# A change to a kernel

A Trainium2 kernel in raw Bass. Each change is traced through the code before it is run; then its result is given, and at the end why.

## The inputs

From the reference program:

~~~python
D_MODEL = 1024
BATCH = 1
SEQ = 512
DEPTH = 2
MLA_HEADS = 8
MLA_NOPE = 64
MLA_ROPE = 32
MLA_V = 64
Q_LORA = 256
KV_LORA = 256
DIFF_HEADS = 4
DIFF_D = 64
D_FF = 4 * D_MODEL
MLA_WIDTH = MLA_HEADS * MLA_V
DIFF_WIDTH = DIFF_HEADS * 2 * DIFF_D
D_MIX = MLA_WIDTH + DIFF_WIDTH
OFF_CQ = 0
OFF_CKV = OFF_CQ + Q_LORA
OFF_KR = OFF_CKV + KV_LORA
OFF_DQ = OFF_KR + MLA_ROPE
OFF_DK = OFF_DQ + DIFF_HEADS * 2 * DIFF_D
OFF_DV = OFF_DK + DIFF_HEADS * 2 * DIFF_D
P_IN = OFF_DV + DIFF_HEADS * 2 * DIFF_D
Q_BLOCK = 128
ROPE_THETA = 10000.0
EPS = 1e-6
SUBLN_EPS = 1e-5
kernel_name = "hybrid_mla_diffattn_alibi_encoder"
_drawn_inputs = setup_inputs
def setup_inputs(seed: int = 0) -> dict:
    key = jax.random.key(seed)
    ks = jax.random.split(key, 18)
    f32 = jnp.float32
    L = DEPTH
    def w(k, shape, fan_in):
        return jax.random.normal(k, shape, f32) * (fan_in ** -0.5)
    def gain(k, shape):
        return 1.0 + 0.01 * jax.random.normal(k, shape, f32)
    return {
        "x": jax.random.normal(ks[0], (BATCH, SEQ, D_MODEL), f32),
        "w_in": w(ks[1], (L, D_MODEL, P_IN), D_MODEL),
        "g_mix": gain(ks[2], (L, D_MODEL)),
        "g_q": gain(ks[3], (L, Q_LORA)),
        "g_kv": gain(ks[4], (L, KV_LORA)),
        "w_uq": w(ks[5], (L, Q_LORA, MLA_HEADS * (MLA_NOPE + MLA_ROPE)), Q_LORA),
        "w_ukv": w(ks[6], (L, KV_LORA, MLA_HEADS * (MLA_NOPE + MLA_V)), KV_LORA),
        "lam_q1": 0.1 * jax.random.normal(ks[7], (L, DIFF_D), f32),
        "lam_k1": 0.1 * jax.random.normal(ks[8], (L, DIFF_D), f32),
        "lam_q2": 0.1 * jax.random.normal(ks[9], (L, DIFF_D), f32),
        "lam_k2": 0.1 * jax.random.normal(ks[10], (L, DIFF_D), f32),
        "g_sub": gain(ks[11], (L, 2 * DIFF_D)),
        "w_out": w(ks[12], (L, D_MIX, D_MODEL), D_MIX),
        "g_mlp": gain(ks[13], (L, D_MODEL)),
        "w_up": w(ks[14], (L, D_MODEL, D_FF), D_MODEL),
        "w_down": w(ks[15], (L, D_FF, D_MODEL), D_FF),
        "g_final": gain(ks[16], (D_MODEL,)),
    }
def setup_inputs(seed=0):
    import zlib
    import numpy as np
    out = dict(_drawn_inputs(seed))
    spreads = {}
    factors = {'g_mix': 5.301,
     'g_q': 8.0,
     'g_kv': 8.0,
     'lam_q2': 4.606,
     'g_sub': 26.975,
     'g_mlp': 5.051,
     'g_final': 32.244}
    for name, (base, spread) in spreads.items():
        noise = np.random.default_rng([zlib.crc32(name.encode()), seed]).standard_normal(out[name].shape)
        drawn = base * np.exp(spread * noise) if base else spread * noise
        out[name] = __import__('jax').numpy.asarray(drawn.astype(out[name].dtype))
    for name, factor in factors.items():
        out[name] = (out[name] * factor).astype(out[name].dtype)
    return out
~~~

## The kernel

This version passes the check below. Parts that the changes do not touch are left out, as marked.

~~~python
import math
from contextlib import ExitStack
import concourse.bass as bass
from concourse import mybir
F32 = mybir.dt.float32
F32R = mybir.dt.float32r
ALU = mybir.AluOpType
ACT = mybir.ActivationFunctionType
AX_X = mybir.AxisListType.X
P = 128
SEQ, D_MODEL, DEPTH = 512, 1024, 2
KD = D_MODEL // P
TT = SEQ // P
MLA_HEADS, NOPE, ROPE, MLA_V = 8, 64, 32, 64
LORA = 256
KC = LORA // P
DIFF_HEADS, DIFF_D = 4, 64
D_FF = 4 * D_MODEL
QK = NOPE + ROPE
DIFF_W = DIFF_HEADS * 2 * DIFF_D
OFF_CQ, OFF_CKV, OFF_KR = 0, LORA, 2 * LORA
OFF_DQ = OFF_KR + ROPE
OFF_DK = OFF_DQ + DIFF_W
OFF_DV = OFF_DK + DIFF_W
P_IN = OFF_DV + DIFF_W
EPS, SUBLN_EPS = 1e-6, 1e-5
ROPE_THETA = 10000.0
FC = 4
CHUNKS = D_FF // (FC * P)
BLK = 1024
# ... lines 31 to 36 left out
G_MIX, G_MLP = 0, DEPTH * KD
# ... lines 38 to 40 left out
G_SUB = G_KV + DEPTH * KC
G_ROWS = G_SUB + DEPTH
# ... lines 43 to 46 left out
LATENT_USES = ["cq0", "cq1", "ckv0", "ckv1", "kr"]
HEAD_USES = [f"{d}{g}" for g in range(DIFF_HEADS) for d in ("dk", "dq")]
# ... lines 49 to 54 left out
        for use in (f"dk{g}", f"dq{g}"):
# ... lines 56 to 58 left out
    for use, n in (("q0", 9), ("kp0", 11), ("v0", 12), ("v1", 13), ("q1", 15), ("v2", 16), ("v3", 18)):
# ... lines 60 to 79 left out
HALVES = list(range(KD // 2, KD)) + list(range(KD // 2))
# ... lines 81 to 90 left out
USES = EARLY_USES + OUTM_USES + MLP_USES
USE = {u: k for k, u in enumerate(USES)}
BANK = {}
# ... lines 94 to 96 left out
        BANK[u] = banks[k % len(banks)]
NTH = {}
BANK_USES = [0] * 4
# ... lines 100 to 102 left out
MISC = ["mix_c", "mix_b", "q_c", "q_b", "kv_c", "kv_b"]
# ... lines 104 to 106 left out
MISC_AT = {m: k for k, m in enumerate(MISC)}
BLOCKS = [(u, 0) for u in LATENT_USES] + [("dv", b) for b in range(TT)] + [(u, 0) for u in HEAD_USES]
# ... lines 109 to 112 left out
BLOCK_AT = {b: k for k, b in enumerate(BLOCKS)}
NBLK = len(BLOCKS)
STAGES = 2
RING = 4
SLOTS = RING + 1
OUTD_AT, OUTM_AT = BLOCK_AT[("outd", 0)], BLOCK_AT[("outm", 2)]
SLOT = [b % RING if b < OUTD_AT else
# ... lines 120 to 122 left out
STAGE = [b % STAGES for b in range(NBLK)]
assert (NBLK - OUTM_AT) % RING == 0
assert SLOT[BLOCK_AT[("ukv", 0)]] == RING - 1
def previous(b, slots=SLOT):
    before = [a for a in range(b) if slots[a] == slots[b]]
    if before:
        return before[-1]
    return max(a for a in range(NBLK) if slots[a] == slots[b]) - NBLK
CHAIN = 3
def trunk(nc, x, w_in, g_mix, g_q, g_kv, w_uq, w_ukv, lam_q1, lam_k1, lam_q2, lam_k2,
# ... lines 133 to 141 left out
    u_hi = place("u_hi", [P, KD, SEQ], F32R)
# ... lines 143 to 157 left out
    xin = place("xin", [P, TT, D_MODEL], F32, region)
# ... lines 159 to 162 left out
    stage = place("stage", [P, STAGES, BLK], F32)
    w_at = at_byte[0]
    w_hi = place("w_hi", [P, SLOTS, BLK], F32R)
# ... lines 166 to 179 left out
    ident = place("ident", [P, P], F32)
# ... lines 181 to 185 left out
    g_rows = place("g_rows", [P, P], F32, region + 16 * kb)
    g_cols = place("g_cols", [P, G_ROWS], F32)
    gsl = place("gsl", [P, DEPTH], F32)
    lam_r = place("lam_r", [4, 2, DIFF_D], F32, region + 17 * kb)
    lam_s = place("lam_s", [4, 4], F32)
    lam_b = place("lam_b", [P, DEPTH], F32)
    nmx = place("nmx", [P, 6], F32)
    rsum = place("rsum", [P, 6], F32)
    coefs = place("coefs", [P, 6], F32)
    tabq = consts[:, C_TABQ:C_TABQ + SEQ]
    tabk = consts[:, C_TABK:C_TABK + SEQ]
    sign = consts[0:4, C_SIGN:C_SIGN + DEPTH]
# ... lines 198 to 203 stand in the diff
            sem = ctx.enter_context(nc.semaphore(name))
            per_layer[id(sem)] = per
            counters.append(sem)
            return sem
        def once(name):
            return ctx.enter_context(nc.semaphore(name))
        stage_full = [once(f"stage_full{s}") for s in range(STAGES)]
        w_hi_made, w_lo_made = counter("w_hi_made", NBLK), counter("w_lo_made", NBLK)
        proj_done = counter("proj_done", len(USES))
        bank_free = [counter(f"bank{b}_free", BANK_USES[b]) for b in range(4)]
        misc_done, misc_free = counter("misc_done", len(MISC)), counter("misc_free", len(MISC))
        u_hi_made, u_lo_made = counter("u_hi_made", 2 * KD), counter("u_lo_made", 2 * KD)
        sq_ready, ss_acc = counter("sq_ready", 2 * KD + 2 * KC), counter("ss_acc", 2 * KD + 2 * KC)
# ... lines 217 to 222 left out
        v_hi_made, k_hi_made = counter("v_hi_made", TT), counter("k_hi_made", MLA_HEADS)
        q_hi_made, q_lo_made = (counter(n, MLA_HEADS) for n in ("q_hi_made", "q_lo_made"))
        sc_done, sc_free = (counter(n, 2 * DSTEPS + MSTEPS) for n in ("sc_done", "sc_free"))
        mx_ready, e_ready = counter("mx_ready", MSTEPS), counter("e_ready", 2 * DSTEPS)
        coef_ready, t1_ready, w_ready = counter("coef_ready", STEPS), counter("t1_ready", DSTEPS), counter("w_ready", DSTEPS)
        p_ready = counter("p_ready", MSTEPS)
        tr_done, pt_hi_made, pt_lo_made = (counter(n, STEPS) for n in ("tr_done", "pt_hi_made", "pt_lo_made"))
        o_half = counter("o_half", MLA_HEADS)
        o_hi_made, o_lo_made = counter("o_hi_made", KD), counter("o_lo_made", KD)
        hid_f, hid_hi_made, hid_lo_made = (counter(n, CHUNKS * FC) for n in ("hid_f", "hid_hi_made", "hid_lo_made"))
        chain_done = counter("chain_done", CHAIN)
# ... lines 234 to 239 stand in the diff
            return (l + 1) * per_layer[id(sem)] + k
        def freed(use):
            return bank_free[BANK[use]]
        def read_out(l, use):
            return freed(use), val(freed(use), l, NTH[use] + 1)
        def taken(l, use):
            return freed(use), val(freed(use), l, NTH[use])
        def stream_ready(l, j):
            return read_out(l - 1, f"down{CHUNKS - 1}_{j}")
        def block_used(l, b):
            if b < 0:
                l, b = l - 1, b + NBLK
            name, i = BLOCKS[b]
            if name == "dv":
                return dv_done, val(dv_done, l, i + 1)
            use = name
            if name in ("uq", "ukv"):
                use = LAST_Q
            elif name in ("outd", "outm"):
                use = f"{name}{2 * i + 1}"
            elif name.startswith("up"):
                use = f"{name}_{i}"
            elif name.startswith("down"):
                use = f"{name}_{2 * i + 1}"
            return proj_done, val(proj_done, l, USE[use] + 1)
        def staged(l, b):
            s = STAGE[b]
            return stage_full[s], (l * STAGE.count(s) + STAGE[:b].count(s) + 1) * 16
# ... lines 268 to 281 left out
        def u_low(k):
            return u_lo[:, (k + KD // 2) % KD, :]
        def layers(eng):
            return range(DEPTH)
        def cols(tile, base, l, per=1):
            return tile[:, bass.ds(l * per + base, 1)]
        def block_parts(b):
# ... lines 289 to 294 left out
            if name == "uq":
                hi = lambda t, s: t[:, s, :].rearrange("p (h c) -> p h c", h=MLA_HEADS)
                st = lambda s: stage[:, s, 0:MLA_HEADS * QK].rearrange("p (h c) -> p h c", h=MLA_HEADS)
                half = ROPE // 2
                return hi, st, [(0, 0, QK), (QK, NOPE + half, half), (QK + half, NOPE, half)]
            if name == "ukv":
                hi = lambda t, s: t[:, s, :].rearrange("p (a h c) -> p h a c", a=2, h=MLA_HEADS)
                st = lambda s: stage[:, s, :].rearrange("p (h a c) -> p h a c", a=2, h=MLA_HEADS)
                return hi, st, [(0, 0, 2)]
            hi = lambda t, s: t[:, s:s + 1, :]
            st = lambda s: stage[:, s:s + 1, :]
            return hi, st, [(0, 0, BLK)]
# ... lines 307 to 353 stand in the diff
                sp.dma_start(out[0, tt * P:(tt + 1) * P, :], yout[:, tt, :]).then_inc(y_out, 16)
            sp.wait_ge(y_out, 16 * TT)
        @block.gpsimd
        def _(pool):
            nc.gpsimd.memset(ident[:, :], 0.0).then_inc(consts_made, 1)
            nc.gpsimd.memset(ones[:, :], 1.0).then_inc(consts_made, 1)
            nc.gpsimd.memset(mhalf[:, :], -0.5).then_inc(consts_made, 1)
            pool.wait_ge(consts_made, 3)
            nc.gpsimd.affine_select(out=ident[:, :], in_=ident[:, :], compare_op=ALU.not_equal, fill=1.0,
                                    base=0, pattern=[[-1, P]], channel_multiplier=1).then_inc(consts_made, 1)
# ... lines 364 to 369 stand in the diff
            def t1(l, i):
                pool.wait_ge(coef_ready, val(coef_ready, l, i + 1))
                t = 2 * (i % 3) + 1
                nc.gpsimd.tensor_scalar(e_slot(t), e_slot(t), coefs[:, t:t + 1], cols(lam_b, 0, l), ALU.mult, ALU.mult
                                        ).then_inc(t1_ready, 1)
            def normalise(l, i):
                pool.wait_ge(coef_ready, val(coef_ready, l, DSTEPS + i + 1))
                t = p_slot(i)
                nc.gpsimd.tensor_scalar(e_t[:, t, :], e_t[:, t, :], coefs[:, t:t + 1], 1.0, ALU.mult, ALU.mult
# ... lines 379 to 395 left out
        def _(act):
            for w, r0, n in ((g_mix, G_MIX, DEPTH * KD), (g_mlp, G_MLP, DEPTH * KD), (g_q, G_Q, DEPTH * KC),
                             (g_kv, G_KV, DEPTH * KC), (g_sub, G_SUB, DEPTH)):
                act.dma_start(g_rows[r0:r0 + n, :], w.rearrange("l (t p) -> (l t) p", p=P)).then_inc(g_in, 16)
            act.dma_start(g_rows[G_FINAL:G_FINAL + KD, :], g_final.rearrange("(t p) -> t p", p=P)).then_inc(g_in, 16)
            def split(l, b):
                s, r = SLOT[b], STAGE[b]
                act.wait_ge(*staged(l, b))
                act.wait_ge(*block_used(l, previous(b)))
                hi, st, parts = block_parts(b)
                for d, f, n in parts:
                    last = nc.scalar.activation(hi(w_hi, s)[:, :, d:d + n], st(r)[:, :, f:f + n], ACT.Copy)
                last.then_inc(w_hi_made, 1)
            def square(l, n, src):
                act.wait_ge(ss_acc, val(ss_acc, l, n - 1))
                nc.scalar.activation(tmp_s[:, n % 2, :], src, ACT.Square).then_inc(sq_ready, 1)
# ... lines 412 to 425 left out
            def hi_pt(l, n):
                act.wait_ge(tr_done, val(tr_done, l, n + 1))
                if n % TT == 0:
                    g = n // TT
                    act.wait_ge(misc_done, val(misc_done, l, MISC_AT[f"pv{g - 1}"] + 1 if g else 0))
                q = n % TT
                nc.scalar.activation(pt_hi[:, :, q * P:(q + 1) * P], TR_BANKS[n % 2].rearrange("p (k c) -> p k c", k=TT),
                                     ACT.Copy).then_inc(pt_hi_made, 1)
            def gen(l, use):
# ... lines 435 to 440 left out
                elif use[0] == "v":
                    tt = int(use[1:])
                    act.wait_ge(proj_done, val(proj_done, l, USE[use] + 1))
                    nc.scalar.activation(v_pack[:, tt, :, 0, :], bank[BANK[use]].rearrange("p (h c) -> p h c", h=MLA_HEADS),
                                         ACT.Copy).then_inc(v_hi_made, 1)
                elif use[0] == "k":
                    j = int(use[2:])
                    act.wait_ge(proj_done, val(proj_done, l, USE[use] + 1))
                    act.wait_ge(sc_done, val(sc_done, l, 2 * DSTEPS + TT * (2 * j - 2) if j else 2 * (DSTEPS - TT)))
                    if j == 1:
                        act.wait_ge(misc_done, val(misc_done, l, MISC_AT[f"pv{DIFF_HEADS - 1}"] + 1))
# ... lines 452 to 455 left out
                elif use[0] == "q":
# ... lines 457 to 459 left out
                    nc.scalar.activation(q_tile(hd)[0], tmp_y[:, 0, :], ACT.Copy).then_inc(q_hi_made, 1)
            def pv_out(l, g):
                act.wait_ge(misc_done, val(misc_done, l, MISC_AT[f"pv{g}"] + 1))
                if g < DIFF_HEADS:
                    act.wait_ge(o_lo_made, val(o_lo_made, l, g))
                    nc.scalar.activation(tmp_s[:, 0, :], MISC_BANK[:, :], ACT.Copy)
                    nc.scalar.activation(tmp_s[:, 1, :], MISC_BANK[:, :], ACT.Square).then_inc(misc_free, 1)
                else:
                    act.wait_ge(misc_free, val(misc_free, l, MISC_AT[f"pv{g}"]))
                    nc.scalar.activation(tmp_s[0:MLA_V, 1, :], MISC_BANK[MLA_V:P, :], ACT.Copy).then_inc(o_half, 1)
            def o_split(l, n, t):
                if n < DIFF_HEADS:
                    act.wait_ge(misc_free, val(misc_free, l, MISC_AT[f"sub{n}_b"] + 1))
# ... lines 473 to 484 stand in the diff
                    square(l, j, h[:, j, :])
                    nc.scalar.activation(gh[:, j, :], h[:, j, :], ACT.Copy, scale=g_cols[:, G_FINAL + j:G_FINAL + j + 1]
                                         ).then_inc(gh_made, 1)
                    return
                if j == 0:
                    act.wait_ge(proj_done, val(proj_done, l - 1, USE[f"up{CHUNKS - 1}_{FC - 1}"] + 1))
# ... lines 491 to 502 stand in the diff
                    split(l, k + RING)
                    if use == "kr":
                        act.wait_ge(proj_done, val(proj_done, l, USE[use] + 1))
                        nc.scalar.activation(krf[0:2 * ROPE, :], bank[BANK[use]][2 * ROPE:4 * ROPE, :], ACT.Copy
                                             ).then_inc(kr_half, 1)
                    elif use != "ckv1":
                        act.wait_ge(*read_out(l, use))
                        square(l, KD + k, e_t[:, k, :])
                for b in range(TT):
                    split(l, BLOCK_AT[("dv", b)] + RING)
                    if b == 0:
                        act.wait_ge(*read_out(l, "ckv1"))
                        square(l, KD + 3, e_t[:, 3, :])
                    if b in (2, 3):
                        for i in (0, 1) if b == 2 else (2, 3):
                            act.wait_ge(c_ready, val(c_ready, l, i + 1))
                            nc.scalar.activation(c_hi[:, i, :], e_t[:, i, :], ACT.Copy).then_inc(c_hi_made, 1)
# ... lines 520 to 525 left out
                for n in range(STEPS + 5):
# ... lines 527 to 539 left out
                    if n in (DSTEPS - 4, DSTEPS + 3):
                        for p in (0, 1) if n == DSTEPS - 4 else (2, 3):
                            act.wait_ge(kr_ready, val(kr_ready, l, 2))
                            act.wait_ge(sc_done, val(sc_done, l, 2 * (DSTEPS - TT)))
                            if p >= 2:
                                act.wait_ge(misc_done, val(misc_done, l, MISC_AT[f"pv{DIFF_HEADS - 1}"] + 1))
# ... lines 546 to 602 left out
        def _(dve):
# ... lines 604 to 608 left out
            def split(l, b):
                s, r = SLOT[b], STAGE[b]
                dve.wait_ge(w_hi_made, val(w_hi_made, l, b + 1))
                if BLOCKS[b][0] == "kr":
                    dve.wait_ge(*block_used(l, previous(b)))
                hi, st, parts = block_parts(b)
                for d, f, n in parts:
                    dst = (hi(w_hi, s)[:, :, 2 * ROPE + d:2 * ROPE + d + n] if BLOCKS[b][0] == "kr"
                           else hi(w_lo, s)[:, :, d:d + n])
                    last = nc.vector.tensor_tensor(dst, st(r)[:, :, f:f + n],
                                                   hi(w_hi, s)[:, :, d:d + n].bitcast(F32), ALU.subtract)
                last.then_inc(w_lo_made, 1)
            def add_square(l, n, first):
                dve.wait_ge(sq_ready, val(sq_ready, l, n + 1))
                if first:
                    nc.vector.tensor_copy(ss[:, :], tmp_s[:, n % 2, :]).then_inc(ss_acc, 1)
                else:
                    dve.wait_ge(ss_acc, val(ss_acc, l, n))
                    nc.vector.tensor_tensor(ss[:, :], ss[:, :], tmp_s[:, n % 2, :], ALU.add).then_inc(ss_acc, 1)
# ... lines 628 to 669 left out
            def gen(l, use):
# ... lines 671 to 681 left out
                elif use[0] == "o":
                    j = int(use[4:])
                    dve.wait_ge(sq_ready, val(sq_ready, l, j + 1))
                    nc.vector.tensor_tensor(h[:, j, :], h[:, j, :], b[:, :], ALU.add).then_inc(freed(use), 1)
                elif use[0] == "q":
                    dve.wait_ge(d_lo_made, val(d_lo_made, l, 2 * DIFF_HEADS))
                    dve.wait_ge(q_lo_made, val(q_lo_made, l, int(use[1:])))
                    nc.vector.tensor_tensor(tmp_y[:, 0, :], b[:, :], tabq, ALU.mult).then_inc(freed(use), 1)
            def gen_low(l, use):
                b = bank[BANK[use]]
                if use[0] == "d":
# ... lines 693 to 695 left out
                    nc.vector.tensor_tensor(lo, tmp_y[:, i % 2, :], hi.bitcast(F32), ALU.subtract).then_inc(d_lo_made, 1)
                    split(l, BLOCK_AT[(use, 0)] + RING)
                elif use[0] == "v":
                    tt = int(use[1:])
                    dve.wait_ge(v_hi_made, val(v_hi_made, l, tt + 1))
                    nc.vector.tensor_tensor(v_pack[:, tt, :, 1, :], b.rearrange("p (h c) -> p h c", h=MLA_HEADS),
                                            v_pack[:, tt, :, 0, :].bitcast(F32), ALU.subtract).then_inc(freed(use), 1)
                elif use[0] == "k":
                    j = int(use[2:])
                    for p in range(2):
                        dve.wait_ge(k_hi_made, val(k_hi_made, l, 2 * j + p + 1))
                        s = 2 * (j % 2) + p
                        last = nc.vector.tensor_tensor(k_pack[0:NOPE, s, 1, :], b[p * NOPE:(p + 1) * NOPE, :],
                                                       k_pack[0:NOPE, s, 0, :].bitcast(F32), ALU.subtract)
                    last.then_inc(freed(use), 1)
# ... lines 711 to 719 left out
            def pv_out(l, g):
                hd = g - DIFF_HEADS
                p = (hd % 2) * MLA_V
                dve.wait_ge(o_half, val(o_half, l, hd + 1))
                dve.wait_ge(o_lo_made, val(o_lo_made, l, DIFF_HEADS + hd // 2))
                nc.vector.tensor_tensor(tmp_s[p:p + MLA_V, 0, :], MISC_BANK[0:MLA_V, :], tmp_s[0:MLA_V, 1, :], ALU.add
                                        ).then_inc(misc_free, 1)
            def stream_low(l, k, j):
                dve.wait_ge(u_hi_made, val(u_hi_made, l, KD + k + 1))
# ... lines 729 to 745 stand in the diff
                    nc.vector.scalar_tensor_tensor(out=u_low(j), in0=h[:, j, :], scalar=cols(g_cols, G_MIX + j, l, KD),
# ... lines 747 to 759 stand in the diff
                    b = bank[BANK[use]]
                    dve.wait_ge(proj_done, val(proj_done, l, USE[use] + 1))
                    if use != "kr":
                        nc.vector.tensor_tensor(e_t[:, k, :], b[:, :], rb[:, :], ALU.mult).then_inc(freed(use), 1)
                        if use == "cq1":
                            add_square(l, KD, True)
                            add_square(l, KD + 1, False)
                    else:
                        if l == 0:
                            dve.wait_ge(c_in, 16)
                            dve.wait_ge(lam_e, 2)
                            nc.vector.tensor_scalar(lam_s[:, 2:2 + DEPTH], sign, lam_s[:, 1:2], None, ALU.mult
                                                    ).then_inc(lam_m, 1)
                        link(l, nc.vector.tensor_tensor(ck[0:2 * ROPE, :], tabk[0:2 * ROPE, :], rb[0:2 * ROPE, :], ALU.mult))
                        dve.wait_ge(kr_half, val(kr_half, l, 1))
                        nc.vector.tensor_tensor(krf[0:2 * ROPE, :], b[0:2 * ROPE, :], krf[0:2 * ROPE, :], ALU.add
                                                ).then_inc(freed(use), 1)
                        dve.wait_ge(*read_out(l, use))
                        link(l, nc.vector.tensor_tensor(krf[0:2 * ROPE, :], krf[0:2 * ROPE, :], ck[0:2 * ROPE, :], ALU.mult))
                        link(l, nc.vector.tensor_copy(ck[0:ROPE, :], krf[ROPE:2 * ROPE, :]))
                        nc.vector.tensor_tensor(krf[NOPE:QK, :], krf[0:ROPE, :], ck[0:ROPE, :], ALU.add
# ... lines 781 to 787 stand in the diff
                        stat_col(l, MISC_AT["q_c"], LORA, EPS)
                        add_square(l, KD + 2, True)
                        add_square(l, KD + 3, False)
                    if b == 1:
                        stat_row(l, MISC_AT["q_b"], rb_c[:, :])
                        for t in range(KC):
                            nc.vector.scalar_tensor_tensor(out=e_t[:, t, :], in0=e_t[:, t, :],
                                                           scalar=cols(g_cols, G_Q + t, l, KC), in1=rb_c[:, :],
                                                           op0=ALU.mult, op1=ALU.mult).then_inc(c_ready, 1)
# ... lines 797 to 803 left out
                for t in range(KC, 2 * KC):
                    nc.vector.scalar_tensor_tensor(out=e_t[:, t, :], in0=e_t[:, t, :],
                                                   scalar=cols(g_cols, G_KV + t - KC, l, KC), in1=rb_c[:, :],
                                                   op0=ALU.mult, op1=ALU.mult).then_inc(c_ready, 1)
# ... lines 808 to 811 left out
                for tt in range(TT):
                    dve.wait_ge(dv_hi_made, val(dv_hi_made, l, tt + 1))
# ... lines 814 to 933 left out
        def _(pe):
            def three(acc, terms, first, last):
                for t, ((a_hi, a_lo), (b_hi, b_lo)) in enumerate(terms):
                    for m, (a, b) in enumerate(((a_hi, b_hi), (a_hi, b_lo), (a_lo, b_hi))):
                        mm = nc.tensor.matmul(acc, a, b, start=first and t == 0 and m == 0,
                                              stop=last and t == len(terms) - 1 and m == 2)
                return mm
            def wtile(s, k, w=P):
                return w_hi[:, s, k * w:(k + 1) * w], w_lo[:, s, k * w:(k + 1) * w]
            def u(k):
                return u_hi[:, k, :], u_low(k)
            def stat_c(l, m, src=None):
                pe.wait_ge(misc_free, val(misc_free, l, m))
                for tt in range(TT):
                    mm = nc.tensor.matmul(MISC_BANK[:, tt:tt + 1], (ss[:, tt * P:(tt + 1) * P] if src is None
                                                                   else src[:, tt * P:(tt + 1) * P]),
                                          ones[:, 0:1], start=True, stop=True)
                mm.then_inc(misc_done, 1)
            def stat_b(l, m, k):
                pe.wait_ge(pow_done, val(pow_done, l, k + 1))
                pe.wait_ge(misc_free, val(misc_free, l, m))
                src = rs if k else rs_mix
                for tt in range(TT):
                    mm = nc.tensor.matmul(MISC_BANK[:, tt * P:(tt + 1) * P], src[:, tt:tt + 1].to_broadcast([P, P]), ident[:, :],
                                          start=True, stop=True)
                mm.then_inc(misc_done, 1)
            def score_pair(l, n):
# ... lines 961 to 966 left out
                for p, (a, b) in enumerate(((dq_hi, k_hi), (dq_hi, k_lo), (dq_lo, k_hi))):
                    for m in range(2):
                        rows = slice(m * DIFF_D, (m + 1) * DIFF_D)
                        mm = nc.tensor.matmul(SC_BANKS[(2 * n + m) % 3][:, :], a[rows, hd, q], b[rows, :],
# ... lines 971 to 985 left out
            def turn(l, n):
# ... lines 987 to 992 left out
                for kt in range(TT):
                    mm = nc.tensor.transpose(TR_BANKS[n % 2][:, kt * P:(kt + 1) * P], e_slot(t)[:, kt * P:(kt + 1) * P],
                                             ident[:, :])
                mm.then_inc(tr_done, 1)
            def values(l, g):
# ... lines 998 to 1009 left out
                for kt in range(TT):
                    for pt in (pt_hi, pt_lo):
                        mm = nc.tensor.matmul(MISC_BANK[:, :], v_pack[:, kt, hd, :, :].rearrange("p a c -> p (a c)"),
# ... lines 1013 to 1016 left out
            def head_sum(l, use, part):
                high, low = block_ready(l, BLOCK_AT[(use, 0)])
                pe.wait_ge(*high)
                pe.wait_ge(*low)
                pe.wait_ge(*taken(l, use))
                for t in part:
                    mm = three(bank[BANK[use]][:, :], [(wtile(SLOT[BLOCK_AT[(use, 0)]], t), u(t))], t == 0, t == KD - 1)
                if part[-1] == KD - 1:
                    mm.then_inc(proj_done, 1)
            def out_sum(l, use, part):
# ... lines 1027 to 1030 left out
                pe.wait_ge(*taken(l, use))
                s = SLOT[BLOCK_AT[(name, j // 2)]]
                for t in part:
# ... lines 1034 to 1036 left out
                    mm = three(bank[BANK[use]][:, :], [(w, o_tile(n))], t == 0, t == TT - 1)
                if part[-1] == TT - 1:
                    mm.then_inc(proj_done, 1)
            def latent_sum(l, use):
                pe.wait_ge(*taken(l, use))
# ... lines 1042 to 1044 left out
                for k in range(KC):
# ... lines 1046 to 1050 left out
                    if use[0] == "q":
                        terms.append((wtile(s, i), (c_hi[:, k, :], c_lo[:, k, :])))
                        continue
                    wv = [t[:, s, :] for t in (w_hi, w_lo)]
                    if use[0] == "k":
                        terms.append((tuple(w[:, i * P:(i + 1) * P] for w in wv), (c_hi[:, KC + k, :], c_lo[:, KC + k, :])))
                    else:
                        terms.append((tuple(c[:, KC + k, i * P:(i + 1) * P] for c in (c_hi, c_lo)),
# ... lines 1059 to 1089 stand in the diff
                for t in range(KD):
                    for m in range(2):
                        mm = nc.tensor.matmul(bank[BANK["kr"]][:, :], w_hi[:, SLOT[BLOCK_AT[("kr", 0)]], t * P:(t + 1) * P],
                                              u(t)[m], start=(t == 0 and m == 0), stop=(t == KD - 1 and m == 1))
                mm.then_inc(proj_done, 1)
                pe.wait_ge(pt_lo_made, val(pt_lo_made, l, 0))
                pe.wait_ge(*read_out(l, "ckv0"))
                pe.wait_ge(*read_out(l, "ckv1"))
                for b in range(TT):
                    pe.wait_ge(w_hi_made, val(w_hi_made, l, BLOCK_AT[("dv", b)] + 1))
                    pe.wait_ge(w_lo_made, val(w_lo_made, l, BLOCK_AT[("dv", b)] + 1))
                    s = SLOT[BLOCK_AT[("dv", b)]]
                    for tt in range(TT):
                        for k in range(2):
                            kk = 2 * b + k
                            mm = three(DV_BANKS[tt][:, :], [((u(kk)[0][:, tt * P:(tt + 1) * P],
                                                              u(kk)[1][:, tt * P:(tt + 1) * P]),
                                                             wtile(s, k, SEQ))], kk == 0, kk == KD - 1)
                    mm.then_inc(dv_done, 1)
                    if b == 0:
                        pe.wait_ge(ss_acc, val(ss_acc, l, KD + 2))
# ... lines 1111 to 1113 left out
                    if b == 2:
                        pe.wait_ge(ss_acc, val(ss_acc, l, KD + 4))
# ... lines 1116 to 1165 left out
                def up_sum(l, c, i, part):
# ... lines 1167 to 1171 left out
                    for k in part:
                        if c == 0:
                            pe.wait_ge(u_lo_made, val(u_lo_made, l, KD + k + 1))
                        mm = three(bank[BANK[use]][:, :], [(wtile(SLOT[BLOCK_AT[(f"up{c}", i)]], HALVES[k]), u(HALVES[k]))],
# ... lines 1176 to 1187 left out
                for kind, c in mlp_order()[1:]:
                    for i in range(FC):
# ... lines 1190 to 1196 left out
                        for j in range(2):
                            use = f"down{c}_{2 * i + j}"
                            pe.wait_ge(*taken(l, use))
                            for t in range(FC):
# ... lines 1201 to 1203 left out
                                mm = three(bank[BANK[use]][:, :], [(w, (hid_hi[:, c % 2, t, :], hid_lo[:, c % 2, t, :]))],
# ... lines 1205 to 1216 left out
            for tt in range(TT):
                for j in range(KD // 2):
                    mm = nc.tensor.transpose(Y_BANKS[1][tt][:, j * P:(j + 1) * P],
# ... lines 1220 to 1224 left out
def shape_constants(np):
# ... lines 1226 to 1231 left out
    scale = f(QK ** -0.5)
# ... lines 1233 to 1261 left out
~~~

## The check

Each version is built for the chip and then run in the instruction-level simulator with its race detector on. The run must end, and the outputs must be finite and agree with the reference within bounds. A version can fail by a data race, a semaphore race, a deadlock, NaN or inf, wrong values, a read of memory that it has not written, or a refusal by the build. The simulator fills memory that was never written with NaN and refuses most reads of bytes that still belong to an earlier tile.

## Change 1, to the kernel above

~~~diff
--- before.py
+++ after.py
@@ -198,6 +198,7 @@
     with ExitStack() as ctx:
         bank = [ctx.enter_context(nc.psum_tensor(f"bank{b}", [P, SEQ], F32)) for b in range(8)]
         MISC_BANK, SC_BANKS, TR_BANKS, DV_BANKS = bank[5], bank[2:5], bank[6:8], [bank[2], bank[3], bank[6], bank[7]]
+        X_BANKS = [bank[b] for b in (4, 5, 6, 7, 2, 3, 4, 5)]
         Y_BANKS = ([bank[b] for b in (4, 6, 7, 0)], [bank[b] for b in (1, 2, 3, 5)])
         per_layer, counters = {}, []
         def counter(name, per):
@@ -234,6 +235,7 @@
         x_in = [once(f"x_in{j}") for j in range(KD // 2)]
         c_in, g_in, lam_in, consts_made = once("c_in"), once("g_in"), once("lam_in"), once("consts_made")
         xt_done, gt_done, gt_copied = once("xt_done"), once("gt_done"), once("gt_copied")
+        h_left, h_right = once("h_left"), once("h_right")
         lam_e, lam_m, lam_done = once("lam_e"), once("lam_m"), once("lam_done")
         gh_made, yt_done, y_left, y_right, y_out = (once(n) for n in ("gh_made", "yt_done", "y_left", "y_right", "y_out"))
         def val(sem, l, k):
@@ -307,47 +309,51 @@
         block = ctx.enter_context(nc.Block())
         @block.sync
         def _(sp):
-            for sem in counters:
-                sp.sem_inc(sem, per_layer[id(sem)] - (2 if any(sem is f for f in bank_free[0:4]) else 0))
+            def load(l, b):
+                name, i = BLOCKS[b]
+                s = STAGE[b]
+                dst = stage[:, s, :]
+                if name == "dv":
+                    src = w_in[l].rearrange("(k p) m -> p k m", p=P)[:, 2 * i:2 * i + 2, OFF_DV:P_IN]
+                    dst = dst.rearrange("p (k m) -> p k m", k=2)
+                elif name == "uq":
+                    src = w_uq[l][i * P:(i + 1) * P, :]
+                    dst = stage[:, s, 0:MLA_HEADS * QK]
+                elif name == "ukv":
+                    src = w_ukv[l][i * P:(i + 1) * P, :]
+                elif name == "kr":
+                    src = w_in[l].rearrange("(k p) m -> p k m", p=P)[:, :, OFF_KR:OFF_DQ]
+                    dst = stage[:, s, 0:KD * ROPE].rearrange("p (k m) -> p k m", k=KD)
+                elif name in ("outd", "outm"):
+                    k0 = KD // 2 if name == "outd" else 0
+                    src = w_out[l].rearrange("(k p) m -> p k m", p=P)[:, k0:k0 + TT, i * 256:(i + 1) * 256]
+                    dst = dst.rearrange("p (k m) -> p k m", k=TT)
+                elif name.startswith("down"):
+                    c = int(name[4:])
+                    src = w_down[l].rearrange("(k p) m -> p k m", p=P)[:, c * FC:(c + 1) * FC, i * 256:(i + 1) * 256]
+                    dst = dst.rearrange("p (k m) -> p k m", k=FC)
+                else:
+                    if name.startswith("up"):
+                        w, c0 = w_up, (int(name[2:]) * FC + i) * P
+                    else:
+                        base = {"cq": OFF_CQ, "ckv": OFF_CKV, "dk": OFF_DK, "dq": OFF_DQ}[name[:-1]]
+                        w, c0 = w_in, base + int(name[-1]) * P
+                    src = w[l].rearrange("(k p) m -> p k m", p=P)[:, :, c0:c0 + P]
+                    dst = dst.rearrange("p (k m) -> p k m", k=KD)
+                sp.dma_start(dst, src).then_inc(stage_full[s], 16)
+            load(0, 0)
             for j in range(KD // 2):
                 sp.dma_start(xin[:, :, j * 2 * P:(j + 1) * 2 * P],
                              x[0].rearrange("(t p) d -> p t d", p=P)[:, :, j * 2 * P:(j + 1) * 2 * P]).then_inc(x_in[j], 16)
+            load(0, 1)
             for l in layers(sp):
-                for b, (name, i) in enumerate(BLOCKS):
-                    if l == 0 and b == 2:
+                for b in range(STAGES if l == 0 else 0, NBLK):
+                    if l == 0 and b == RING:
                         sp.dma_start(consts[:, :], cst).then_inc(c_in, 16)
-                    s, last = STAGE[b], previous(b, STAGE)
+                    last = previous(b, STAGE)
                     sp.wait_ge(w_hi_made, val(w_hi_made, l, last + 1))
                     sp.wait_ge(w_lo_made, val(w_lo_made, l, last + 1))
-                    dst = stage[:, s, :]
-                    if name == "dv":
-                        src = w_in[l].rearrange("(k p) m -> p k m", p=P)[:, 2 * i:2 * i + 2, OFF_DV:P_IN]
-                        dst = dst.rearrange("p (k m) -> p k m", k=2)
-                    elif name == "uq":
-                        src = w_uq[l][i * P:(i + 1) * P, :]
-                        dst = stage[:, s, 0:MLA_HEADS * QK]
-                    elif name == "ukv":
-                        src = w_ukv[l][i * P:(i + 1) * P, :]
-                    elif name == "kr":
-                        src = w_in[l].rearrange("(k p) m -> p k m", p=P)[:, :, OFF_KR:OFF_DQ]
-                        dst = stage[:, s, 0:KD * ROPE].rearrange("p (k m) -> p k m", k=KD)
-                    elif name in ("outd", "outm"):
-                        k0 = KD // 2 if name == "outd" else 0
-                        src = w_out[l].rearrange("(k p) m -> p k m", p=P)[:, k0:k0 + TT, i * 256:(i + 1) * 256]
-                        dst = dst.rearrange("p (k m) -> p k m", k=TT)
-                    elif name.startswith("down"):
-                        c = int(name[4:])
-                        src = w_down[l].rearrange("(k p) m -> p k m", p=P)[:, c * FC:(c + 1) * FC, i * 256:(i + 1) * 256]
-                        dst = dst.rearrange("p (k m) -> p k m", k=FC)
-                    else:
-                        if name.startswith("up"):
-                            w, c0 = w_up, (int(name[2:]) * FC + i) * P
-                        else:
-                            base = {"cq": OFF_CQ, "ckv": OFF_CKV, "dk": OFF_DK, "dq": OFF_DQ}[name[:-1]]
-                            w, c0 = w_in, base + int(name[-1]) * P
-                        src = w[l].rearrange("(k p) m -> p k m", p=P)[:, :, c0:c0 + P]
-                        dst = dst.rearrange("p (k m) -> p k m", k=KD)
-                    sp.dma_start(dst, src).then_inc(stage_full[s], 16)
+                    load(l, b)
             for tt in range(TT):
                 sp.wait_ge(y_left, tt + 1)
                 sp.wait_ge(y_right, tt + 1)
@@ -364,6 +370,10 @@
             for side, (a, b) in enumerate(((lam_q1, lam_q2), (lam_k1, lam_k2))):
                 pool.dma_start(lam_r[0:2, side, :], a).then_inc(lam_in, 16)
                 pool.dma_start(lam_r[2:4, side, :], b).then_inc(lam_in, 16)
+            pool.wait_ge(*staged(0, 1))
+            pool.wait_ge(*block_used(0, previous(1)))
+            pool.wait_ge(w_hi_made, val(w_hi_made, 0, 1))
+            nc.gpsimd.tensor_copy(w_hi[:, SLOT[1], :], stage[:, STAGE[1], :]).then_inc(w_hi_made, 1)
             def power(l, m, k, dst):
                 pool.wait_ge(misc_free, val(misc_free, l, m + 1))
                 nc.gpsimd.tensor_tensor(dst[:, :], rc[:, :], mhalf[:, :], ALU.pow).then_inc(pow_done, 1)
@@ -473,12 +483,6 @@
                 else:
                     act.wait_ge(misc_free, val(misc_free, l, MISC_AT[f"pv{2 * n - DIFF_HEADS + 1}"] + 1))
                 nc.scalar.activation(t[0], tmp_s[:, 0, :], ACT.Copy).then_inc(o_hi_made, 1)
-            for j in range(1, KD, 2):
-                act.wait_ge(xt_done, j + 1)
-                nc.scalar.activation(h[:, j, :], bank[j % 4][:, :], ACT.Copy).then_inc(bank_free[j % 4], 1)
-            for b in range(2):
-                split(0, b)
-            act.wait_ge(gt_copied, 1)
             def stream(l, j):
                 act.wait_ge(*stream_ready(l, j))
                 if l == DEPTH:
@@ -491,12 +495,38 @@
                 nc.scalar.activation(u_hi[:, j, :], h[:, j, :], ACT.Copy, scale=cols(g_cols, G_MIX + j, l, KD)
                                      ).then_inc(u_hi_made, 1)
                 square(l, j, h[:, j, :])
-            for j in range(KD):
-                stream(0, j)
+            def first_high(j):
+                act.wait_ge(xt_done, j + 1)
+                nc.scalar.activation(u_hi[:, j, :], X_BANKS[j][:, :], ACT.Copy, scale=cols(g_cols, G_MIX + j, 0, KD)
+                                     ).then_inc(u_hi_made, 1)
+            def first_copy(j):
+                act.wait_ge(u_lo_made, val(u_lo_made, 0, j + 1))
+                nc.scalar.activation(h[:, j, :], X_BANKS[j][:, :], ACT.Copy).then_inc(h_left, 1)
+            split(0, 0)
+            act.wait_ge(gt_copied, 1)
+            for j in range(4):
+                first_high(j)
+            first_copy(0)
+            first_copy(1)
+            for j in range(4, KD):
+                first_high(j)
+            act.wait_ge(h_left, 2)
+            square(0, 0, h[:, 0, :])
+            square(0, 1, h[:, 1, :])
+            first_copy(4)
+            act.wait_ge(w_hi_made, val(w_hi_made, 0, 2))
+            split(0, 2)
+            first_copy(2)
+            first_copy(3)
+            act.wait_ge(h_left, 5)
+            for n, j in enumerate((4, 2, 3)):
+                square(0, n + 2, h[:, j, :])
+            split(0, 3)
+            for j in range(5, KD):
+                act.wait_ge(h_right, j - 4)
+                square(0, j, h[:, j, :])
             for l in layers(act):
                 if l == 0:
-                    for b in range(2, RING):
-                        split(0, b)
                     act.wait_ge(lam_e, 1)
                     nc.scalar.activation(lam_s[:, 1:2], lam_s[:, 0:1], ACT.Exp).then_inc(lam_e, 1)
                 for k, use in enumerate(LATENT_USES):
@@ -729,17 +759,6 @@
                 nc.vector.scalar_tensor_tensor(out=u_low(j), in0=h[:, j, :], scalar=cols(g_cols, G_MLP + j, l, KD),
                                                in1=u_hi[:, j, :].bitcast(F32), op0=ALU.mult, op1=ALU.subtract
                                                ).then_inc(u_lo_made, 1)
-            for j in range(0, KD, 2):
-                dve.wait_ge(xt_done, j + 1)
-                nc.vector.tensor_copy(h[:, j, :], bank[j % 4][:, :]).then_inc(bank_free[j % 4], 1)
-                if j == 0:
-                    dve.wait_ge(gt_done, 1)
-                    nc.vector.tensor_copy(g_cols[:, :], bank[6][:, 0:G_ROWS]).then_inc(gt_copied, 1)
-            dve.wait_ge(lam_in, 64)
-            nc.vector.tensor_tensor_reduce(lam_r[:, 0, :], lam_r[:, 0, :], lam_r[:, 1, :], 1.0, 0.0, ALU.mult, ALU.add,
-                                           lam_s[:, 0:1]).then_inc(lam_e, 1)
-            for b in range(2):
-                split(0, b)
             def stream(l, j):
                 if l < DEPTH:
                     dve.wait_ge(u_hi_made, val(u_hi_made, l, j + 1))
@@ -747,13 +766,38 @@
                                                    in1=u_hi[:, j, :].bitcast(F32), op0=ALU.mult, op1=ALU.subtract
                                                    ).then_inc(u_lo_made, 1)
                 add_square(l, j, j == 0)
+            def first_low(j):
+                dve.wait_ge(u_hi_made, val(u_hi_made, 0, j + 1))
+                nc.vector.scalar_tensor_tensor(out=u_low(j), in0=X_BANKS[j][:, :], scalar=cols(g_cols, G_MIX + j, 0, KD),
+                                               in1=u_hi[:, j, :].bitcast(F32), op0=ALU.mult, op1=ALU.subtract
+                                               ).then_inc(u_lo_made, 1)
+            def first_copy(j):
+                nc.vector.tensor_copy(h[:, j, :], X_BANKS[j][:, :]).then_inc(h_right, 1)
+            for sem in counters:
+                dve.sem_inc(sem, per_layer[id(sem)])
+            dve.wait_ge(gt_done, 1)
+            nc.vector.tensor_copy(g_cols[:, :], bank[1][:, 0:G_ROWS]).then_inc(gt_copied, 1)
+            split(0, 0)
+            dve.wait_ge(gt_copied, 1)
             for j in range(KD):
-                stream(0, j)
+                first_low(j)
+            split(0, 1)
+            first_copy(5)
+            add_square(0, 0, True)
+            add_square(0, 1, False)
+            split(0, 2)
+            first_copy(6)
+            first_copy(7)
+            for n in range(2, KD):
+                add_square(0, n, False)
+            split(0, 3)
+            dve.wait_ge(lam_in, 64)
+            nc.vector.tensor_tensor_reduce(lam_r[:, 0, :], lam_r[:, 0, :], lam_r[:, 1, :], 1.0, 0.0, ALU.mult, ALU.add,
+                                           lam_s[:, 0:1]).then_inc(lam_e, 1)
+            split(0, RING)
+            split(0, RING + 1)
             for l in layers(dve):
                 chain[0] = 0
-                if l == 0:
-                    for b in range(2, RING):
-                        split(0, b)
                 stat_col(l, MISC_AT["mix_c"], D_MODEL, EPS)
                 stat_row(l, MISC_AT["mix_b"], rb[:, :])
                 for k, use in enumerate(LATENT_USES):
@@ -781,7 +825,8 @@
                                                 ).then_inc(kr_ready, 1)
                         nc.vector.tensor_tensor(krf[QK:P, :], krf[0:ROPE, :], ck[0:ROPE, :], ALU.add
                                                 ).then_inc(kr_ready, 1)
-                    split(l, k + RING)
+                    if l or k >= 2:
+                        split(l, k + RING)
                 for b in range(TT):
                     split(l, BLOCK_AT[("dv", b)] + RING)
                     if b == 0:
@@ -1059,31 +1104,66 @@
                                       tuple(w[:, MLA_HEADS * NOPE:] for w in wv)))
                 three(acc, terms, True, True).then_inc(proj_done, 1)
             pe.wait_ge(consts_made, 4)
+            for i in range(16):
+                nc.tensor.transpose(bank[7][:, 0:P], ident[:, :], ident[:, :])
             pe.wait_ge(g_in, 96)
-            nc.tensor.transpose(bank[6][:, 0:G_ROWS], g_rows[0:G_ROWS, :], ident[0:G_ROWS, 0:G_ROWS]).then_inc(gt_done, 1)
-            for j in range(KD):
+            nc.tensor.transpose(bank[1][:, 0:G_ROWS], g_rows[0:G_ROWS, :], ident[0:G_ROWS, 0:G_ROWS]).then_inc(gt_done, 1)
+            def first_turn(j):
                 pe.wait_ge(x_in[j // 2], 16)
-                if j >= 4:
-                    pe.wait_ge(bank_free[j % 4], val(bank_free[j % 4], -1, -1 + BANK_USES[j % 4]))
+                if j >= 6:
+                    pe.wait_ge(u_lo_made, val(u_lo_made, 0, j - 5))
+                    pe.wait_ge(h_left, j - 5)
                 for tt in range(TT):
-                    mm = nc.tensor.transpose(bank[j % 4][:, tt * P:(tt + 1) * P], xin[:, tt, j * P:(j + 1) * P], ident[:, :])
+                    mm = nc.tensor.transpose(X_BANKS[j][:, tt * P:(tt + 1) * P], xin[:, tt, j * P:(j + 1) * P], ident[:, :])
                 mm.then_inc(xt_done, 1)
+            def first_sum(part):
+                for k in part:
+                    pe.wait_ge(u_hi_made, val(u_hi_made, 0, k + 1))
+                    for m, w in enumerate(wtile(SLOT[0], k)):
+                        nc.tensor.matmul(bank[BANK["cq0"]][:, :], w, u_hi[:, k, :], start=(k == 0 and m == 0), stop=False)
+            for j in range(4):
+                first_turn(j)
+            pe.wait_ge(w_hi_made, val(w_hi_made, 0, 1))
+            pe.wait_ge(w_lo_made, val(w_lo_made, 0, 1))
+            pe.wait_ge(*taken(0, "cq0"))
+            first_sum(range(0, 2))
+            first_turn(4)
+            first_turn(5)
+            first_sum(range(2, 4))
+            first_turn(6)
+            first_turn(7)
+            first_sum(range(4, KD))
+            for k in range(KD):
+                pe.wait_ge(u_lo_made, val(u_lo_made, 0, k + 1))
+                mm = nc.tensor.matmul(bank[BANK["cq0"]][:, :], wtile(SLOT[0], k)[0], u_low(k), start=False, stop=k == KD - 1)
+            mm.then_inc(proj_done, 1)
+            pe.wait_ge(gt_copied, 1)
+            head_sum(0, "cq1", range(KD))
+            pe.wait_ge(h_left, 5)
+            head_sum(0, "ckv0", range(KD))
+            pe.wait_ge(h_right, 3)
+            pe.wait_ge(ss_acc, val(ss_acc, 0, KD))
+            stat_c(0, MISC_AT["mix_c"])
+            head_sum(0, "ckv1", range(0, KD // 2))
+            stat_b(0, MISC_AT["mix_b"], 0)
+            head_sum(0, "ckv1", range(KD // 2, KD))
             for l in layers(pe):
-                for use in ("cq0", "cq1"):
-                    pe.wait_ge(w_hi_made, val(w_hi_made, l, BLOCK_AT[(use, 0)] + 1))
-                    pe.wait_ge(w_lo_made, val(w_lo_made, l, BLOCK_AT[(use, 0)] + 1))
-                    pe.wait_ge(*taken(l, use))
-                for t in range(KD):
-                    pe.wait_ge(u_lo_made, val(u_lo_made, l, t + 1))
+                if l:
                     for use in ("cq0", "cq1"):
-                        mm = three(bank[BANK[use]][:, :], [(wtile(SLOT[BLOCK_AT[(use, 0)]], t), u(t))], t == 0, t == KD - 1)
-                        if t == KD - 1:
-                            mm.then_inc(proj_done, 1)
-                pe.wait_ge(ss_acc, val(ss_acc, l, KD))
-                stat_c(l, MISC_AT["mix_c"])
-                head_sum(l, "ckv0", range(KD))
-                stat_b(l, MISC_AT["mix_b"], 0)
-                head_sum(l, "ckv1", range(KD))
+                        pe.wait_ge(w_hi_made, val(w_hi_made, l, BLOCK_AT[(use, 0)] + 1))
+                        pe.wait_ge(w_lo_made, val(w_lo_made, l, BLOCK_AT[(use, 0)] + 1))
+                        pe.wait_ge(*taken(l, use))
+                    for t in range(KD):
+                        pe.wait_ge(u_lo_made, val(u_lo_made, l, t + 1))
+                        for use in ("cq0", "cq1"):
+                            mm = three(bank[BANK[use]][:, :], [(wtile(SLOT[BLOCK_AT[(use, 0)]], t), u(t))], t == 0, t == KD - 1)
+                            if t == KD - 1:
+                                mm.then_inc(proj_done, 1)
+                    pe.wait_ge(ss_acc, val(ss_acc, l, KD))
+                    stat_c(l, MISC_AT["mix_c"])
+                    head_sum(l, "ckv0", range(KD))
+                    stat_b(l, MISC_AT["mix_b"], 0)
+                    head_sum(l, "ckv1", range(KD))
                 pe.wait_ge(w_hi_made, val(w_hi_made, l, BLOCK_AT[("kr", 0)] + 1))
                 pe.wait_ge(w_lo_made, val(w_lo_made, l, BLOCK_AT[("kr", 0)] + 1))
                 pe.wait_ge(*taken(l, "kr"))
~~~

### Trace

**Step 1. The hunks in order.**
- Names: adds `X_BANKS` (banks 4,5,6,7,2,3,4,5) and the semaphores `h_left`, `h_right`.
- sync: the initial `sem_inc` loop leaves. The block load becomes `load(l, b)`. Blocks 0 and 1 are issued around the x loads, and `cst` moves to b == RING (4).
- gpsimd: copies block 1 from `stage` into `w_hi[:, SLOT[1], :]` and increments `w_hi_made`.
- scalar: the h copies and splits 0, 1 leave. `first_high`, `first_copy`, split 0, split 2, split 3 and squares 0..7 come in, and the split loop in the layer goes.
- vector: initial `sem_inc`, `g_cols` copied from bank 1, `first_low`, copies 5..7, splits 0..3, the lambda reduction, then `split(0, RING)` and `split(0, RING + 1)`. In the latent loop the split now stands under `if l or k >= 2`.
- tensor: warm-up transposes in bank 7, `first_turn`, `first_sum`, the layer-0 latent sums ahead of the loop, and `if l:` over the old ones.

**Step 2. Initial counts.** `val` gives `(l + 1) * per_layer + k`, so layer 0 starts from one full `per_layer`. Previously banks 0..3 got two less, and the removed h copies supplied those two each (eight copies over `j % 4`). Now the full number is added and no copy increments `bank_free`. Totals agree.

Can scalar increment `w_hi_made` before vector's initial increment? `split(0, 0)` waits on `block_used(0, previous(0))`, a `proj_done` value of layer -1, which only the initial increment can give. `counters` holds `w_hi_made` ahead of `proj_done`, so that increment came first. `u_hi_made` is guarded by `gt_copied`, which vector raises after its loop.

**Step 3. Block loads.** Block 0 is in stage 0 and block 1 in stage 1, each with its own `stage_full`. Block 2 waits for `w_hi_made` and `w_lo_made` at NBLK+1, block 3 for NBLK+2, block 4 for NBLK+3, block 5 for NBLK+4. No load refills a stage before both readers have finished. `cst` is issued before block 4's waits, and vector's first printed use waits for `c_in`.

**Step 4. The gpsimd copy.** Are both operands legal for the engine? Both are in SBUF and neither is PSUM. It waits for `staged(0, 1)`, for the slot's old use and for `w_hi_made` at NBLK+1, then raises it to NBLK+2. Scalar waits for `val(w_hi_made, 0, 2)` before `split(0, 2)`, so the counter's two writers cannot swap. The output is F32R and vector subtracts that same stored value for the low part. The Trainium skill does not say how this copy rounds; the reading here is an ordinary cast on write.

**Step 5. Input transposes and PSUM reuse.** Turns 0..5 fill banks 4,5,6,7,2,3. Turn 6 reuses bank 4 and waits for `u_lo_made` at 1 and `h_left` at 1; turn 7 reuses bank 5 and waits for 2 and 2. Scalar's copies run 0,1,4,2,3, so `h_left` 1 and 2 are indeed copies 0 and 1. Each `first_copy` on scalar waits for vector's `first_low` of the same j, so those two engines do not read one bank together. Turn 6 needs scalar's copies 0 and 1, which stand before `first_high(4)`, and those need vector's low parts 0 and 1, which need only `first_high(0)` and `(1)`. No circle here.

The bank 1 transpose of the gains is read under `gt_done`, and `head_sum(0, "cq1")` follows a wait for `gt_copied`. The `stat_c` write into bank 5 follows `h_right` at 3, which covers copy 7.

**Step 6. Squares.** Square n waits for `ss_acc` at n-1. Scalar makes squares 0, 1, then split 2, copies 2, 3, squares 2, 3, 4. Vector, after split 1 and copy 5, makes adds 0 and 1, then split 2 (needs scalar's split 2, available), copies 6, 7, adds 2 onward. Square 4 needs `ss_acc` 3, meaning add 2, which needs square 2. Then come split 3 and squares 5, 6, 7 against adds 3..7. For square 7, `ss_acc` 6 means add 5, after square 5. This section completes.

**Step 7. The lambda reduction.** Scalar opens layer 0 with `act.wait_ge(lam_e, 1)`. Vector raises `lam_e` before its `split(0, RING)`, so scalar gets through.

**Step 8. The two moved splits.** Vector now runs `split(0, 4)` and `split(0, 5)` ahead of `stat_col` and the latent loop. Can scalar supply their high parts by then? Vector's split starts with `dve.wait_ge(w_hi_made, val(w_hi_made, l, b + 1))`, so b = 4 wants NBLK+5 and b = 5 wants NBLK+6.

The supply: split 0 gives +1, gpsimd +2, split 2 +3, split 3 +4. The rest comes from scalar's latent loop. At k = 0, `split(l, k + RING)` is block 4; it needs `proj_done` of `cq0`, which tensor has produced from steps 5 and 6. That gives +5, and vector passes `split(0, 4)`.

Scalar then, still at k = 0 with use `cq0`, takes the branch `elif use != "ckv1": act.wait_ge(*read_out(l, use))`. `read_out(0, "cq0")` is `val(freed(use), 0, NTH[use] + 1)` on the bank's free counter. The increment for `cq0` is vector's `nc.vector.tensor_tensor(e_t[:, k, :], b[:, :], rb[:, :], ALU.mult).then_inc(freed(use), 1)` inside the layer loop, after `split(0, RING + 1)`.

Vector at b = 5 waits for NBLK+6, which is scalar's split of block 5 at k = 1, after that same `read_out` wait.

**Step 9. Can anything else break the circle?** The initial count on `bank_free` is exactly `BANK_USES`, and step 2 showed that no copy adds to it any more. Later uses of that bank are gated by `taken`, so they cannot raise it first. The only printed writers of `w_hi_made` are scalar's `split` and the single gpsimd copy. Some gpsimd and scalar lines are left out, but the latent loop's start is fully printed. The old order had vector read out `cq0` first and split block 4 after, then `cq1` and block 5, which matched scalar's interleaving; the new placement does not.

**Step 10. The others.** Tensor finishes `cq0`, `cq1`, `ckv0`, `stat_c` and half of `ckv1`, then waits in `stat_b` for `pow_done`, which needs vector's `stat_col`. gpsimd waits for the same. sync has loaded block 5 and cannot go on to block 7, as its stage is still held. Every engine is stopped, on any schedule.

**Step 11. Weighing.** The start-up hand-overs in banks, stages and counters close by their waits. The cast on gpsimd leaves a little doubt. The forecast is a hang in layer 0: vector in `split(0, RING + 1)` on `w_hi_made`, and scalar in `read_out(0, "cq0")`.

Verdict before the run: it deadlocks (chance of passing: 3 in 100).

### Result

The version deadlocked.

~~~text
DeadlockException: Deadlock detected!
simulate(): machine quiescent with 11 timeline(s) still parked — deadlock:
  Core 0: ACT waits for DVE, DVE waits for ACT.
  Core 0: ACT is stuck at I-993 (EventSemaphore, just before kernel.py:421): bank0_free (Sem105) is 44 and must be >= 45. DVE I-2836 (TensorTensor, kernel.py:807) would add 1, but comes 4 instructions after I-2829, where DVE is stuck; 87 more instructions would add to it.
  Core 0: DVE is stuck at I-2829 (TensorTensor, kernel.py:648): w_hi_made (Sem102) is 98 and must be >= 99. ACT I-997 (Activation, kernel.py:417) would add 1, but comes 3 instructions after I-993, where ACT is stuck; 180 more instructions would add to it.
  Core 0: SP is stuck at I-125 (EventSemaphore, just before kernel.py:343): w_hi_made (Sem102) is 98 and must be >= 99. ACT I-997 (Activation, kernel.py:417) would add 1, but comes 3 instructions after I-993, where ACT is stuck; 180 more instructions would add to it.
  Core 0: PL is stuck at I-692 (TensorTensor, kernel.py:379): misc_free (Sem110) is 28 and m
~~~

## Trying a fix

Step 8 found this fault. Its circle is ACT needing `bank0_free` at 45 (44 seen) against DVE needing `w_hi_made` at 99 (98 seen). Scalar must supply blocks 4 and 5 before `read_out(0, "cq0")`; moving its splits preserves vector's early ones.

~~~diff
--- before.py
+++ after.py
@@ -530,6 +530,9 @@
                     act.wait_ge(lam_e, 1)
                     nc.scalar.activation(lam_s[:, 1:2], lam_s[:, 0:1], ACT.Exp).then_inc(lam_e, 1)
+                    split(0, RING)
+                    split(0, RING + 1)
                 for k, use in enumerate(LATENT_USES):
-                    split(l, k + RING)
+                    if l or k >= 2:
+                        split(l, k + RING)
                     if use == "kr":
                         act.wait_ge(proj_done, val(proj_done, l, USE[use] + 1))
~~~

Scalar's splits 4 and 5 need only staged data and `proj_done` of `cq0` and `cq1`, none of which waits for `stat_col`. Vector can then pass both splits and read out `cq0`. Block order and the total of `w_hi_made` stay as before, and layer 1 is unchanged. The risks left are a later fault that the hang hid, in overlapping memory or in the gpsimd cast, and they look smaller than the case for passing. Chance of passing: 86 in 100.

The patched version passed the check.

The pass confirms that supplying blocks 4 and 5 on scalar ahead of the read-out wait removes the circle, and that no second fault lay behind the hang in the simulator; the patched version was not run on a chip. It is a cure: vector's early splits stay, and no wait is added. Moving vector's two splits back behind the read-outs was another place to mend.

## Why change 1 failed

The rule that decides the case comes from the code's own waits: each engine runs its stream in order, so where two engines hand over to each other in both directions, neither may wait for a step that the other has placed behind a wait which needs a later step of the first. The two orders may differ as long as no such circle closes.

Before the change, vector read out `cq0` and `cq1` before its own `split(l, k + RING)` of the same k, so scalar's read-out wait before its split of block 5 needed nothing that vector had placed behind that block.

A chip would hang too: the Trainium skill's page "Debugging Trainium Hangs" lists unsatisfiable semaphore waits as a cause of hangs.

The trace in hindsight. The forecast of a deadlock was right, by the real cause; steps 8 and 9 decided it.

Two slips have no bearing on the outcome. Step 5: "Turn 6 needs scalar's copies 0 and 1". `pe.wait_ge(h_left, j - 5)` gives 1 at j = 6, so copy 0 alone. Step 9: "The only printed writers of `w_hi_made`" leaves out vector's initial `dve.sem_inc`, which adds `per_layer` once before the layers and cannot break the circle.

The reading in step 4 of how the gpsimd copy rounds was a guess. The patched version keeps that copy, so the check accepts it; the chip's rounding stays open.

To carry over. When one engine's half of a paired step is moved earlier, find where the other engine makes its half, and check whether a wait before that point needs something the first engine now does only later.
